# A change to a kernel

A Trainium2 kernel in Tile for eight cores. Each change is traced through the code before it is run; then its result is given, and at the end why.

## The inputs

From the reference program:

~~~python
D_MODEL = 1024
BATCH = 1
SEQ = 256
DEPTH = 2
N_MIXERS = 4
D_FF = 2816
N_MOD = 9
EPS = 1e-6
Q_BLOCK = 128
GRID_W = 64
POOL_WINDOWS = (2, 4, 8, 16)
N_POOL = len(POOL_WINDOWS)
POOL_GROUP = D_MODEL // N_POOL
DIFF_HEADS = 8
DIFF_HEAD_DIM = D_MODEL // DIFF_HEADS // 2
DIFF_V_DIM = 2 * DIFF_HEAD_DIM
ROPE_THETA = 500000.0
ROT_DIM = DIFF_HEAD_DIM // 4
GQA_HEADS = 8
GQA_KV_HEADS = 2
GQA_HEAD_DIM = D_MODEL // GQA_HEADS
GQA_GROUP = GQA_HEADS // GQA_KV_HEADS
GQA_Q_DIM = GQA_HEADS * GQA_HEAD_DIM
GQA_KV_DIM = GQA_KV_HEADS * GQA_HEAD_DIM
AXIAL_THETA = 10000.0
AXIAL_DIM = GQA_HEAD_DIM // 2
CONV_WIDTH = 3
kernel_name = "hybrid_interleaved_adaln_encoder"
_drawn_inputs = setup_float32
def setup_float32(seed: int = 0) -> dict:
    key = jax.random.key(0)
    ks = jax.random.split(key, 24)
    def nrm(k, shape, scale):
        return jax.random.normal(k, shape, jnp.float32) * scale
    D = D_MODEL
    return {
        "x": nrm(ks[0], (BATCH, SEQ, D), 1.0),
        "c": nrm(ks[1], (BATCH, D), 1.0),
        "mod_w": nrm(ks[2], (DEPTH, D, N_MOD * D), 0.5 * D ** -0.5),
        "mod_b": nrm(ks[3], (DEPTH, N_MOD * D), 0.02),
        "norm_g": 1.0 + nrm(ks[4], (DEPTH, 3, D), 0.1),
        "ffn_w_gu": nrm(ks[5], (DEPTH, 2, D, 2 * D_FF), D ** -0.5),
        "ffn_w_down": nrm(ks[6], (DEPTH, 2, D_FF, D), D_FF ** -0.5),
        "pool_w": nrm(ks[7], (N_POOL, POOL_GROUP, POOL_GROUP), POOL_GROUP ** -0.5),
        "pool_scale": 1.0 + nrm(ks[8], (D,), 0.1),
        "diff_w_qkv": nrm(ks[9], (D, 3 * D), D ** -0.5),
        "diff_lambda": nrm(ks[10], (4, DIFF_HEAD_DIM), 0.1),
        "diff_subln_g": 1.0 + nrm(ks[11], (DIFF_V_DIM,), 0.1),
        "diff_w_o": nrm(ks[12], (D, D), D ** -0.5),
        "gqa_w_qkv": nrm(ks[13], (D, GQA_Q_DIM + 2 * GQA_KV_DIM), D ** -0.5),
        "gqa_q_norm_g": 1.0 + nrm(ks[14], (GQA_HEAD_DIM,), 0.1),
        "gqa_k_norm_g": 1.0 + nrm(ks[15], (GQA_HEAD_DIM,), 0.1),
        "gqa_w_o": nrm(ks[16], (D, D), D ** -0.5),
        "conv_w_in": nrm(ks[17], (D, 3 * D), D ** -0.5),
        "conv_w": nrm(ks[18], (CONV_WIDTH, D), CONV_WIDTH ** -0.5),
        "conv_w_out": nrm(ks[19], (D, D), D ** -0.5),
        "final_g": 1.0 + nrm(ks[20], (D,), 0.1),
    }
def setup_float32(seed=0):
    import zlib
    import numpy as np
    out = dict(_drawn_inputs(seed))
    spreads = {}
    factors = {'diff_lambda': 2.956, 'diff_subln_g': 2.836}
    for name, (base, spread) in spreads.items():
        noise = np.random.default_rng([zlib.crc32(name.encode()), seed]).standard_normal(out[name].shape)
        drawn = base * np.exp(spread * noise) if base else spread * noise
        out[name] = __import__('jax').numpy.asarray(drawn.astype(out[name].dtype))
    for name, factor in factors.items():
        out[name] = (out[name] * factor).astype(out[name].dtype)
    return out
def setup_inputs():
    return {k: jnp.asarray(v).astype(jnp.bfloat16) for k, v in setup_float32(0).items()}
~~~

## The kernel

This version passes the check below.

~~~python
import math
import ml_dtypes
import numpy as np
import concourse.bass as bass
from concourse import mybir
F32 = mybir.dt.float32
BF = mybir.dt.bfloat16
I32 = mybir.dt.int32
ACTF = mybir.ActivationFunctionType
OP = mybir.AluOpType
AX = mybir.AxisListType
CORES = ("core_a", "core_b", "hbm")
EPS = 1e-6
FF = 352
LAM_INIT = 0.8 - 0.6 * math.exp(-0.3)
def input_shard_spec():
    return {
        "c": (None, CORES),
        "mod_w": (None, CORES, None),
        "ffn_w_down": (None, None, CORES, None),
        "diff_w_o": (CORES, None),
    }
def _tables():
    ident = np.eye(128, dtype=np.float32)
    rot = np.zeros((128, 128), np.float32)
    for b in (0, 64):
        for d in range(8):
            rot[b + d, b + d + 8] = -1.0
            rot[b + d + 8, b + d] = 1.0
    cb = np.concatenate([ident, rot.T, np.full((128, 128), 1.0 / 1024, np.float32),
                         np.full((128, 128), 1.0 / 128, np.float32), np.zeros((128, 256), np.float32)], axis=1)
    left = np.float32(EPS)
    for k in range(3):
        part = np.float32(ml_dtypes.bfloat16(left))
        cb[k, 512:640] = part
        left = np.float32(left - part)
    cb[0:3, 640:768] = 1.0
    inv = 1.0 / (500000.0 ** (np.arange(0, 16, 2, dtype=np.float64) / 16))
    ang = np.arange(256)[None, :] * inv[:, None]
    cs = np.ones((128, 256), np.float32)
    sn = np.zeros((128, 256), np.float32)
    for b in (0, 64):
        for h in (0, 8):
            cs[b + h:b + h + 8] = np.cos(ang)
            sn[b + h:b + h + 8] = np.sin(ang)
    rope = np.concatenate([cs, sn], axis=1)
    pool = np.zeros((8, 2, 96), np.float32)
    for r in range(8):
        for s in range(2):
            t = 128 * s + 16 * r + np.arange(16)
            for g, w in enumerate((2, 4, 8, 16)):
                cnt = np.clip(t + w // 2, 0, 256) - np.clip(t - w // 2, 0, 256)
                pool[r, s, g * 16:(g + 1) * 16] = 1.0 / cnt
            tw = 128 * s + 16 * r - 8 + np.arange(32)
            pool[r, s, 64:96] = (tw >= 0) & (tw < 256)
    pool = np.repeat(pool.reshape(8, 1, 192), 128, axis=1).reshape(1024, 192)
    return cb.astype(ml_dtypes.bfloat16), rope, np.ascontiguousarray(pool)
def kernel(tc, ins, outs):
    E = mybir.EngineType
    with tc.manual_schedule(engines={E.PE, E.DVE, E.Activation, E.Pool, E.SP}):
        _body(tc, ins, outs)
def _body(tc, ins, outs):
    nc = tc.nc
    v, sc, pe, gp = nc.vector, nc.scalar, nc.tensor, nc.gpsimd
    G = [list(range(8))]
    cb_np, rope_np, pool_np = _tables()
    cb_d = nc.inline_tensor(cb_np, name="cb_tab")
    rope_d = nc.inline_tensor(rope_np, name="rope_tab")
    pool_d = nc.inline_tensor(pool_np, name="pool_tab")
    with (
        tc.sbuf_pool(name="wt", bufs=1) as W,
        tc.sbuf_pool(name="wk", bufs=2) as K,
        tc.psum_pool(name="ps", bufs=3) as PS,
    ):
        def wt(shape, dt, name, tag=None):
            return W.tile(shape, dt, name=name, tag=tag or name)
        def ps_gu(shape=(128, 512), dt=F32):
            return PS.tile(list(shape), dt, name="gu", tag="gu", bufs=5)
        ps_y = ps_gu
        def ps_r(shape=(128, 512), dt=F32):
            return PS.tile(list(shape), dt, name="rd", tag="rd", bufs=1)
        x_sb = wt([128, 2, 1024], BF, "x_sb", "wg11")
        xn = wt([128, 2, 1024], BF, "xn", "wu11")
        xTp = wt([128, 8, 272], BF, "xTp", "wd11")
        h0 = wt([128, 8, 272], BF, "h0", "wqkv")
        c_sb = wt([128, 1], BF, "c_sb")
        lamb = wt([128, 256], BF, "lamb")
        cb = wt([128, 768], BF, "cb")
        tr1 = wt([128, 128], BF, "tr1")
        tr2 = wt([128, 128], BF, "tr2")
        poolt = wt([128, 192], F32, "poolt")
        subg = wt([128, 1], BF, "subg")
        MP = ((0, 16), (16, 8), (24, 24), (48, 24))
        modw = [[None] * 4, [None] * 4]
        wg = [[None, None], [None, None]]
        wu = [[None, None], [None, None]]
        wd = [[None, None], [None, None]]
        late = {}
        def q_mod(l, i):
            b, n = MP[i]
            modw[l][i] = t = wt([128, n * 128], BF, f"modw{l}{i}", f"modw{i}")
            h = n * 64 if n > 16 else n * 128
            for k in range(0, n * 128, h):
                yield h * 128 * 2 / 3.3e5, t[:, k:k + h], ins["mod_w"][l][:, b * 128 + k:b * 128 + k + h]
        def q_gu(l, j, which):
            src = ins["ffn_w_gu"][l][j].rearrange("(c p) f -> p c f", p=128)
            t = (wg, wu)[which]
            t[l][j] = wt([128, 8, FF], BF, f"w{which}{l}{j}", f"w{'gu'[which]}{l}{j}")
            for k, e in ((0, 4), (4, 8)) if (l, j, which) != (0, 0, 1) else ((0, 4), (4, 6), (6, 8)):
                yield 0.275 * (e - k), t[l][j][:, k:e, :], src[:, k:e, bass.ds(pid_s * FF + 2816 * which, FF)]
        def q_d(l, j):
            src = ins["ffn_w_down"][l][j]
            t = wd[l][j] = wt([128, 3, 1024], BF, f"wd{l}{j}")
            yield 1.56, t[:, 0:2, :], src[0:256, :].rearrange("(a p) d -> p a d", p=128)
            yield 0.6, t[0:96, 2, :], src[256:352, :]
        def q_small():
            yield 0.1, tr2[0:72, :], ins["mod_b"][1].rearrange("(b p) -> b p", p=128)
            yield 0.05, tr2[72:80, :], ins["pool_scale"].rearrange("(c p) -> c p", p=128)
            yield 0.05, tr2[80:88, :], ins["final_g"].rearrange("(c p) -> c p", p=128)
            yield 0.3, poolt[:], pool_d[bass.ds(pid_s * 128, 128), :]
            yield 0.2, lamb[:], ins["diff_lambda"].rearrange("a d -> (a d)").partition_broadcast(128)
            yield 0.1, subg[:], ins["diff_subln_g"].rearrange("(p a) -> p a", a=1)
        def q_pool():
            late["pw"] = t = wt([128, 8, 256], BF, "pw")
            yield 1.6, t[:], ins["pool_w"].rearrange("g (k p) e -> p (g k) e", p=128)
        def q_qkv():
            qsrc = ins["diff_w_qkv"].rearrange("(c p) f -> p c f", p=128)
            late["wqkv"] = t = wt([128, 8, 3, 128], BF, "wqkv")
            for i in range(3):
                yield 1.46, t[:, :, i, :], qsrc[:, :, bass.ds(pid_s * 128 + 1024 * i, 128)]
        def q_att():
            late["rope"] = t = wt([128, 512], F32, "rope")
            yield 0.8, t[:], rope_d[:, :]
            late["wo"] = t = wt([128, 1024], BF, "wo")
            yield 0.8, t[:], ins["diff_w_o"][:, :]
        def stream(*gens):
            for key, g in gens:
                for item in g:
                    yield key, item
                done.add(key)
        done = set()
        held = []
        def pull(gen, budget=1e9, until=None, gate=None):
            strict = isinstance(budget, tuple)
            if strict:
                budget = budget[0]
            while budget > 0 and (until is None or until not in done):
                got = held.pop() if held else next(gen, None)
                if got is None:
                    break
                if strict and got[1][0] > budget:
                    held.append(got)
                    break
                if until is not None and until in done:
                    held.append(got)
                    break
                _, (cost, o, i) = got
                ld = nc.sync.dma_start(out=o, in_=i)
                budget -= cost
                if gate is not None:
                    tc.add_manual_dep(ld.ins, gate.ins.name,
                                      mybir.DependencyInfo(mybir.DependencyClass.Sync, mybir.DependencyReason.DATA),
                                      reason="the send goes first")
        junk = wt([128, 2], F32, "junk")
        gp.memset(junk[:], 0.0)
        nc.sync.dma_start(out=x_sb[:, 0, :], in_=ins["x"][0][0:128, :])
        sc.dma_start(out=c_sb[:], in_=ins["c"].rearrange("a p -> p a"))
        nc.sync.dma_start(out=x_sb[:, 1, :], in_=ins["x"][0][128:256, :])
        sc.activation(out=junk[:], in_=junk[:], func=ACTF.Silu)
        pull(stream((None, q_mod(0, 0))))
        nc.sync.dma_start(out=cb[:], in_=cb_d[:, :])
        nc.sync.dma_start(out=tr1[0:72, :], in_=ins["mod_b"][0].rearrange("(b p) -> b p", p=128))
        nc.sync.dma_start(out=tr1[72:120, :], in_=ins["norm_g"].rearrange("l n (c p) -> (l n c) p", p=128))
        pid_s = nc.sync.partition_id()
        pid_v = nc.vector.partition_id()
        wu00 = q_gu(0, 0, 1)
        pull(stream(("wu00", wu00)), 1.5)
        rest = stream(("wu00", wu00), ("gu00", q_gu(0, 0, 0)), ("m01", q_mod(0, 1)), ("wd00", q_d(0, 0)), ("m02", q_mod(0, 2)),
                      ("small", q_small()),
                      ("m03", q_mod(0, 3)), ("pw", q_pool()), ("gu01", q_gu(0, 1, 1)), ("gu01", q_gu(0, 1, 0)),
                      ("wd01", q_d(0, 1)), ("m11", q_mod(1, 0)), ("m11", q_mod(1, 1)), ("m11", q_mod(1, 2)),
                      ("gu10", q_gu(1, 0, 1)), ("gu10", q_gu(1, 0, 0)), ("wd10", q_d(1, 0)),
                      ("qkv", q_qkv()), ("att", q_att()), ("m12", q_mod(1, 3)), ("gu11", q_gu(1, 1, 0)), ("gu11", q_gu(1, 1, 1)),
                      ("wd11", q_d(1, 1)), ("end", iter(())))
        ident = cb[:, 0:128]
        rotT = cb[:, 128:256]
        ones_d = cb[:, 256:384]
        ones_e = cb[:, 384:512]
        eps3 = cb[0:3, 512:640]
        one3 = cb[0:3, 640:768]
        m_in = [[wt([128, n], F32, f"m_in{i}") for i, (_, n) in enumerate(MP)]]
        m_out = [[wt([128, 8, n], F32, f"m_out{i}") for i, (_, n) in enumerate(MP)]]
        m_in1 = wt([128, 48], F32, "m_inL")
        m_out1 = wt([128, 8, 48], F32, "m_outL")
        m_in.append([None, None, None, wt([128, 24], F32, "m_inL2")])
        m_out.append([None, None, None, wt([128, 8, 24], F32, "m_outL2")])
        rs_w = [32, 16, 16, 16, 16]
        rs_out = [[wt([128, 8, 8, rs_w[i]], BF, f"rs{i}{s}") for s in range(2)] for i in range(5)]
        ag_out = [[wt([128, 8, 8, 16], BF, f"ag{i}{s}") for s in range(2)] for i in range(4)]
        fin_out = [[wt([128, 512], BF, f"fo{s}{h}") for h in range(2)] for s in range(2)]
        shared = [t[:] for a in fin_out + rs_out + ag_out + m_out + [[m_out1]] for t in a if t is not None]
        nsem = len(shared)
        with tc.collective(replica_groups=G, shared_outs=shared, sems=nsem) as cc:
            sems = list(cc.sems)
            def send(out, src, last, budget=0.0, until=None, **kw):
                s = sems.pop(0)
                inc = cc.remote_dma_broadcast_einops(out, src, remote_sem=s, **kw)
                pull(rest, budget, until, gate=last)
                cc.wait_inc(s, inc, acquire=[out])
            def gather(out, src, last, budget=0.0):
                send(out, src, last, repeat="R p c w -> S p R c w", budget=budget)
            def scatter(out, src, last, budget=4.6):
                send(out, src, last, rearrange="R p S c w -> S p R c w", budget=budget)
            def need(key):
                pull(rest, until=key)
            def rsqrt(out, m, between=None):
                w = m.shape[-1]
                n = m.shape[0]
                a = K.tile([n, w], F32, name="na_", tag=f"na{n}_{w}")
                v.tensor_scalar(out=out.bitcast(I32), in0=m.bitcast(I32), scalar1=-0.5, scalar2=1594953887.0,
                                op0=OP.mult, op1=OP.add)
                v.tensor_tensor(out=a[:], in0=out, in1=out, op=OP.mult)
                v.tensor_tensor(out=a[:], in0=a[:], in1=m, op=OP.mult)
                if between is not None:
                    between()
                v.scalar_tensor_tensor(out=a[:], in0=a[:], scalar=-2.25330509, in1=a[:], op0=OP.add, op1=OP.mult)
                v.scalar_tensor_tensor(out=out, in0=a[:], scalar=2.28251872, in1=out, op0=OP.add, op1=OP.mult)
            zt = wt([128, 512], BF, "zt")
            v.memset(zt[:], 0.0)
            cact = wt([128, 1], BF, "cact")
            sc.activation(out=cact[:], in_=c_sb[:], func=ACTF.Silu)
            def mod_all(l, parts, m_in, m_out, bank=ps_r, **kw):
                p = bank()
                n = 0
                for i in parts:
                    for b in range(MP[i][1]):
                        pe.matmul(p[:, n:n + 1], lhsT=modw[l][i][:, b * 128:(b + 1) * 128],
                                  rhs=cact[:], start=True, stop=True)
                        n += 1
                last = sc.activation(out=m_in[:], in_=p[:, 0:n], func=ACTF.Copy)
                send(m_out[:], m_in[:], last, repeat="R p b -> S p R b", **kw)
            def mod_part(l, i, **kw):
                mod_all(l, (i,), m_in[l][i], m_out[l][i], **kw)
            mod = [wt([128, 72], F32, f"mod{l}") for l in range(2)]
            def mod_done(l, i, e=None):
                e = e or v
                b0, n = MP[i] if l == 0 or i == 3 else (0, 48)
                mo = m_out[l][i] if l == 0 or i == 3 else m_out1
                if e is v:
                    v.tensor_reduce(out=mod[l][:, b0:b0 + n], in_=mo[:].rearrange("p r b -> p b r"),
                                    axis=AX.X, op=OP.add)
                else:
                    h = K.tile([128, 4, n], F32, name="mh", tag=f"mh{n}", bufs=1)
                    e.tensor_tensor(out=h[:], in0=mo[:, 0:4, :], in1=mo[:, 4:8, :], op=OP.add)
                    e.tensor_tensor(out=h[:, 0:2, :], in0=h[:, 0:2, :], in1=h[:, 2:4, :], op=OP.add)
                    e.tensor_tensor(out=mod[l][:, b0:b0 + n], in0=h[:, 0, :], in1=h[:, 1, :], op=OP.add)
                src = pt[l][:, b0:b0 + n]
                e.tensor_tensor(out=mod[l][:, b0:b0 + n], in0=mod[l][:, b0:b0 + n], in1=src, op=OP.add)
                todo = ((((make_A, 0),), ((make_G, 0),), ((make_G, 1), (make_A, 1)), ((make_A, 2), (make_G, 2))),
                        (((make_A, 0), (make_G, 0), (make_A, 1)), None, None, ((make_G, 1), (make_A, 2), (make_G, 2))))
                for f, k in todo[l][i]:
                    f(l, k, e)
            v.memset(xTp[:, :, 0:8], 0.0)
            v.memset(xTp[:, :, 264:272], 0.0)
            v.memset(h0[:, :, 0:8], 0.0)
            v.memset(h0[:, :, 264:272], 0.0)
            ss = wt([128, 2], F32, "ss")
            rst = wt([128, 2], F32, "rst")
            sh = wt([128, 2, 2], F32, "sh")
            for a in range(2):
                sc.activation(out=xn[:, a, 0:512], in_=x_sb[:, a, 0:512], func=ACTF.Square, accum_out=sh[:, 0, a:a + 1])
                v.scalar_tensor_tensor(out=xn[:, a, 512:1024], in0=x_sb[:, a, 512:1024], scalar=1.0,
                                       in1=x_sb[:, a, 512:1024], op0=OP.mult, op1=OP.mult,
                                       accum_out=sh[:, 1, a:a + 1])
            v.tensor_tensor(out=ss[:], in0=sh[:, 0, :], in1=sh[:, 1, :], op=OP.add)
            v.tensor_scalar(out=ss[:], in0=ss[:], scalar1=1.0 / 1024, scalar2=EPS, op0=OP.mult, op1=OP.add)
            rsqrt(rst[:], ss[:])
            for a in range(2):
                v.tensor_scalar(out=xn[:, a, :], in0=x_sb[:, a, :], scalar1=rst[:, a:a + 1], scalar2=None, op0=OP.mult)
            def warm(n, w=512):
                p = ps_gu()
                for _ in range(n):
                    pe.matmul(p[:, 0:w], lhsT=zt[:, 0:128], rhs=zt[:, 0:w], start=True, stop=True)
            def fill(n):
                p = ps_r()
                for _ in range(n):
                    pe.matmul(p[:, 0:512], lhsT=zt[:, 0:128], rhs=zt[:], start=True, stop=True)
            warm(8)
            mod_part(0, 0, budget=1e9, until="wd00")
            warm(4)
            pt = [wt([128, n], F32, f"pt{n}") for n in (120, 88)]
            def tabs(t, i, n):
                p = ps_r((128, 1024), BF)
                pe.transpose(p[:, 0:n], t[0:n, :], ident[0:n, 0:n])
                sc.activation(out=pt[i][:], in_=p[:, 0:n], func=ACTF.Copy)
            tabs(tr1, 0, 120)
            xnp = [ps_y((128, 4, 256), BF) for _ in range(2)]
            for a in range(2):
                for c in range(8):
                    pe.transpose(xnp[c // 4][:, c % 4, a * 128:(a + 1) * 128], xn[:, a, c * 128:(c + 1) * 128], ident)
            gT = [[pt[0][:, 72 + (l * 3 + n) * 8:72 + (l * 3 + n) * 8 + 8] for n in range(3)] for l in range(2)]
            pscale = pt[1][:, 72:80]
            fing = pt[1][:, 80:88]
            def blk(l, j):
                return mod[l][:, 8 * j:8 * j + 8]
            A = [[wt([128, 8], F32, f"A{l}{n}") for n in range(3)] for l in range(2)]
            B = [[blk(l, 3 * n) for n in range(3)] for l in range(2)]
            Gt = [[wt([128, 8], F32, f"G{l}{n}") for n in range(3)] for l in range(2)]
            def make_A(l, n, e):
                sc1 = blk(l, 3 * n + 1)
                if e is v:
                    v.scalar_tensor_tensor(out=A[l][n][:], in0=sc1, scalar=1.0, in1=gT[l][n], op0=OP.add, op1=OP.mult)
                else:
                    e.tensor_tensor(out=A[l][n][:], in0=sc1, in1=gT[l][n], op=OP.mult)
                    e.tensor_tensor(out=A[l][n][:], in0=A[l][n][:], in1=gT[l][n], op=OP.add)
            def make_G(l, n, e):
                g = blk(l, 3 * n + 2)
                if n == 1 and l == 0:
                    e.tensor_tensor(out=Gt[l][n][:], in0=g, in1=pscale, op=OP.mult)
                else:
                    e.tensor_scalar(out=Gt[l][n][:], in0=g, scalar1=0.5 if n != 1 else 1.0, scalar2=None, op0=OP.mult)
            xtp = [ps_y((128, 8, 128), BF) for _ in range(2)]
            for a in range(2):
                for c in range(8):
                    pe.transpose(xtp[a][:, c, :], x_sb[:, a, c * 128:(c + 1) * 128], ident)
            fill(3)
            mod_done(0, 0)
            def affine(eng, out, in_, a, b):
                if eng is sc:
                    sc.activation(out=out, in_=in_, func=ACTF.Identity, scale=a, bias=b)
                else:
                    v.tensor_scalar(out=out, in0=in_, scalar1=a, scalar2=b, op0=OP.mult, op1=OP.add)
            for lo, hi in ((0, 136), (136, 256)):
                for c in (0, 4, 1, 5, 2, 6, 3, 7):
                    affine((sc, v)[c // 4], h0[:, c, 8 + lo:8 + hi], xnp[c // 4][:, c % 4, lo:hi],
                           A[0][0][:, c:c + 1], B[0][0][:, c:c + 1])
            for a in range(2):
                v.tensor_copy(out=xTp[:, :, 8 + 128 * a:136 + 128 * a], in_=xtp[a][:])
            xw = [wt([128, 8, 32], BF, f"xw{s}") for s in range(2)]
            for s in range(2):
                v.tensor_copy(out=xw[s][:], in_=xTp[:, :, bass.ds(pid_v * 16 + 128 * s, 32)])
            def ffn_gen(hch, n, l, j, ns, i_rs, s, budget=4.6, acts=(0, 2), ahead=0, order=tuple(range(8)), ufirst=False):
                need(f"gu{l}{j}")
                hid = K.tile([128, 3, n], BF, name="hid", tag=f"hid{n}")
                need(f"wd{l}{j}")
                w = 32 if n == 144 else 16
                ys = K.tile([128, 8, 8, w], BF, name="ys", tag="ys")
                ps = {}
                def part(cp, fs, hs=(0, 1)):
                    if cp not in ps:
                        ps[cp] = ps_y()
                    for h in hs:
                        c = 2 * cp + h
                        for f in fs:
                            m = 96 if f == 2 else 128
                            pe.matmul(ps[cp][:, h * n:(h + 1) * n], lhsT=wd[l][j][0:m, f, c * 128:(c + 1) * 128],
                                      rhs=hid[0:m, f, :], start=f == 0, stop=f == 2, skip_group_check=True)
                def proj(p, k, f):
                    m = 96 if f == 2 else 128
                    for c in order:
                        pe.matmul(p[0:m, k * n:(k + 1) * n], lhsT=(wg, wu)[k][l][j][:, c, f * 128:f * 128 + m],
                                  rhs=hch(c), start=c == order[0], stop=c == order[7])
                banks = []
                if ufirst:
                    for f in range(3):
                        banks.append(ps_gu())
                        proj(banks[f], 1, f)
                        yield
                for f in range(3):
                    m = 96 if f == 2 else 128
                    p = banks[f] if ufirst else ps_gu()
                    ex = K.tile([128, n], F32, name="ex", tag="ex", bufs=3)
                    if not ufirst:
                        proj(p, 1, f)
                        yield
                    proj(p, 0, f)
                    sc.activation(out=ex[0:m, :], in_=p[0:m, 0:n], func=ACTF.Silu)
                    if f == 2:
                        for cp in range(ahead):
                            part(cp, (0, 1), (0,))
                    yield
                    v.tensor_tensor(out=hid[0:m, f, :], in0=ex[0:m, :], in1=p[0:m, n:2 * n], op=OP.mult)
                    yield
                for cp in range(4):
                    part(cp, (2,) if cp < ahead else (0, 1, 2), (0,))
                    part(cp, (0, 1, 2), (1,))
                    last = evac(cp in acts, ys, ps[cp], n, cp, Gt[l][ns], w)
                    if cp == 3:
                        scatter(rs_out[i_rs][s][:], ys[:], last, budget)
                    yield
            def evac(act, ys, p, n, cp, gate, w):
                src = p[:, 0:2 * n]
                if act:
                    for h in range(2):
                        c = 2 * cp + h
                        view = bass.AP(src.tensor, src.offset + h * n, [list(src.ap[0]), [16, 8], [1, w]])
                        last = sc.activation(out=ys[:, :, c, :], in_=view, func=ACTF.Copy, scale=gate[:, c:c + 1])
                    return last
                view = bass.AP(src.tensor, src.offset, [list(src.ap[0]), [16, 8], [n, 2], [1, w]])
                g = gate[:, 2 * cp:2 * cp + 2].unsqueeze(1).unsqueeze(3).to_broadcast([128, 8, 2, w])
                return v.tensor_tensor(out=ys[:, :, 2 * cp:2 * cp + 2, :], in0=view, in1=g, op=OP.mult)
            def reduce_psum(rs, w, extra=None, bank=ps_r):
                p = bank((128, 8, w))
                if extra is not None:
                    pe.matmul(p[:], lhsT=ident, rhs=extra, start=True, stop=False)
                for r in range(8):
                    pe.matmul(p[:], lhsT=ident, rhs=rs[:, r, :, :], start=r == 0 and extra is None, stop=r == 7)
                return p
            xps = [PS.tile([128, 8, 16], F32, name=f"xps{s}", tag=f"xps{s}", bufs=1) for s in range(2)]
            def seed(s, x):
                xh = K.tile([128, 8, 16], BF, name="xh", tag="xh")
                xl = K.tile([128, 8, 16], BF, name="xl", tag="xl")
                v.tensor_copy(out=xh[:], in_=x)
                v.tensor_tensor(out=xl[:], in0=x, in1=xh[:], op=OP.subtract)
                yield
                pe.matmul(xps[s][:], lhsT=ident, rhs=xh[:], start=True, stop=False)
                pe.matmul(xps[s][:], lhsT=ident, rhs=xl[:], start=False, stop=True)
            def reduce_add(rs, s):
                for r in range(8):
                    pe.matmul(xps[s][:], lhsT=ident, rhs=rs[:, r, :, :], start=False, stop=r == 7,
                              skip_group_check=True)
                return xps[s]
            def bc_c(t, w):
                return t.unsqueeze(2).to_broadcast([128, 8, w])
            hook = [None, None]
            def norm(x, w, a, b, out, sq_act=False):
                sq = K.tile([128, 8, w], BF, name="sq", tag=f"sq{w}")
                if sq_act:
                    sc.activation(out=sq[:], in_=x, func=ACTF.Square)
                else:
                    v.tensor_tensor(out=sq[:], in0=x, in1=x, op=OP.mult)
                xa = K.tile([128, 8, w], F32, name="xa", tag=f"xa{w}")
                v.tensor_tensor(out=xa[:], in0=x, in1=bc_c(a, w), op=OP.mult)
                yield
                p = ps_r((128, w))
                pe.matmul(p[:], lhsT=eps3, rhs=one3[:, 0:w], start=True, stop=False)
                for c in range(8):
                    pe.matmul(p[:], lhsT=ones_d, rhs=sq[:, c, :], start=False, stop=c == 7)
                r = K.tile([128, w], F32, name="rs", tag=f"rs{w}")
                rsqrt(r[:], p[:], lambda: hook[0] and hook[0]())
                yield
                rb = r[:].unsqueeze(1).to_broadcast([128, 8, w])
                if b is None:
                    return v.tensor_tensor(out=out, in0=xa[:], in1=rb, op=OP.mult)
                v.tensor_tensor(out=xa[:], in0=xa[:], in1=rb, op=OP.mult)
                if hook[1] is not None:
                    hook[1]()
                return v.tensor_tensor(out=out, in0=xa[:], in1=b, op=OP.add)
            def norm_gather(x, l, n, i, s, sq_act=False):
                h = K.tile([128, 8, 16], BF, name="hs", tag="hs", bufs=4)
                last = yield from norm(x, 16, A[l][n][:], bc_c(B[l][n], 16), h[:], sq_act)
                gather(ag_out[i][s][:], h[:], last, {(0, 0): 6.6, (2, 1): 1e9}.get((i, s), 0.0))
            def chain(i_rs, s, l, n, i):
                x = reduce_add(rs_out[i_rs][s], s)
                yield from norm_gather(x[:], l, n, i, s, True)
            def final_chain(s):
                x = reduce_add(rs_out[4][s], s)
                sq = K.tile([128, 8, 16], BF, name="sq", tag="sq16")
                sc.activation(out=sq[:], in_=x[:], func=ACTF.Square)
                h = K.tile([128, 8, 16], BF, name="hs", tag="hs", bufs=4)
                v.tensor_tensor(out=h[:], in0=x[:], in1=bc_c(fing, 16), op=OP.mult)
                yield
                pm = ps_r((16, 1))
                pe.matmul(pm[:], lhsT=one3[:, 0:16], rhs=eps3[:, 0:1], start=True, stop=False)
                for c in range(8):
                    pe.matmul(pm[:], lhsT=sq[:, c, :], rhs=ones_d[:, 0:1], start=False, stop=c == 7)
                p0, p1 = ps_gu((16, 4, 128), BF), ps_gu((16, 4, 128), BF)
                for c in range(8):
                    pe.transpose((p0, p1)[c // 4][:, c % 4, :], h[:, c, :], ident)
                r = K.tile([16, 1], F32, name="fr", tag="fr")
                sc.activation(out=r[:], in_=pm[:], func=ACTF.Sqrt)
                v.reciprocal(out=r[:], in_=r[:])
                yield
                ft = K.tile([16, 8, 128], BF, name="ft", tag="ys")
                f0, f1 = ft[:, 0:4, :], ft[:, 4:8, :]
                l1 = v.tensor_scalar(out=f1, in0=p1[:], scalar1=r[:], scalar2=None, op0=OP.mult)
                l0 = sc.activation(out=f0, in_=p0[:], func=ACTF.Copy, scale=r[:])
                for h, t, last in ((1, f1, l1), (0, f0, l0)):
                    send(fin_out[s][h][:], t.rearrange("p c d -> p (c d)"), last, repeat="R p f -> S (R p) f")
                for h in (1, 0):
                    (sc, nc.sync)[h].dma_start(out=outs[0][0][128 * s:128 * s + 128, 512 * h:512 * h + 512], in_=fin_out[s][h][:])
            pinv = [poolt[:, 96 * s:96 * s + 64].rearrange("p (g t) -> p g t", g=4) for s in range(2)]
            pmask = [poolt[:, 96 * s + 64:96 * s + 96] for s in range(2)]
            def pool_chain(s):
                pw = late["pw"]
                bm = wt([128, 8, 32], F32, f"bm{s}")
                v.tensor_tensor(out=bm[:], in0=bc_c(B[0][1], 32),
                                in1=pmask[s].unsqueeze(1).to_broadcast([128, 8, 32]), op=OP.mult)
                yield
                x1 = reduce_psum(rs_out[0][s], 32, xw[s][:], ps_gu)
                h = K.tile([128, 8, 32], F32, name="hw", tag="hw")
                xk = K.tile([128, 8, 16], F32, name="xk", tag="xk")
                g = norm(x1[:], 32, A[0][1][:], bm[:], h[:], sq_act=True)
                next(g)
                sc.activation(out=xk[:], in_=x1[:, :, 8:24], func=ACTF.Copy)
                yield
                yield from g
                yield
                t2 = K.tile([128, 8, 32], F32, name="t2", tag="t2")
                t4 = K.tile([128, 6, 32], F32, name="t4", tag="t4")
                t8 = K.tile([128, 4, 32], F32, name="t8", tag="t8")
                t16 = K.tile([128, 2, 16], F32, name="t16", tag="t16")
                v.tensor_tensor(out=t2[:, :, 1:32], in0=h[:, :, 0:31], in1=h[:, :, 1:32], op=OP.add)
                v.tensor_tensor(out=t4[:, :, 2:31], in0=t2[:, 2:8, 1:30], in1=t2[:, 2:8, 3:32], op=OP.add)
                yield
                v.tensor_tensor(out=t8[:, :, 4:29], in0=t4[:, 2:6, 2:27], in1=t4[:, 2:6, 6:31], op=OP.add)
                v.tensor_tensor(out=t16[:], in0=t8[:, 2:4, 4:20], in1=t8[:, 2:4, 12:28], op=OP.add)
                d = K.tile([128, 8, 16], F32, name="pd", tag="pd")
                parts = (t2[:, 0:2, 8:24], t4[:, 0:2, 8:24], t8[:, 0:2, 8:24], t16[:])
                for g in range(4):
                    v.tensor_tensor(out=d[:, 2 * g:2 * g + 2, :], in0=parts[g],
                                    in1=pinv[s][:, g, :].unsqueeze(1).to_broadcast([128, 2, 16]), op=OP.mult)
                db = K.tile([128, 8, 16], BF, name="pdb", tag="pdb")
                v.tensor_tensor(out=db[:], in0=d[:], in1=h[:, :, 8:24], op=OP.subtract)
                yield
                p = ps_gu((128, 8, 16))
                for g in range(4):
                    for e in range(2):
                        for k in range(2):
                            pe.matmul(p[:, 2 * g + e, :], lhsT=pw[:, 2 * g + k, e * 128:(e + 1) * 128],
                                      rhs=db[:, 2 * g + k, :], start=k == 0, stop=k == 1)
                x2 = K.tile([128, 8, 16], F32, name="x2", tag="x2")
                v.tensor_tensor(out=x2[:], in0=p[:], in1=bc_c(Gt[0][1][:], 16), op=OP.mult)
                v.tensor_tensor(out=x2[:], in0=x2[:], in1=xk[:], op=OP.add)
                yield from norm_gather(x2[:], 0, 2, 0, s)
                yield
                yield from seed(s, x2[:])
            def hcols(i, s):
                return lambda c: ag_out[i][s][:, :, c, :]
            def run(*order):
                for g in order:
                    if isinstance(g, int):
                        (fill if g > 0 else warm)(abs(g))
                    else:
                        next(g, None)
            def pair(f, ch, mid=None, done=None):
                run(f, f, f, f)
                if done is not None:
                    done()
                run(ch, f)
                hook[0] = lambda: run(f)
                run(ch)
                hook[0] = None
                run(f, f)
                later = mid() if mid is not None else None
                hook[1] = lambda: run(f)
                run(ch)
                hook[1] = None
                if later is not None:
                    later()
                for g in (ch, f):
                    for _ in g:
                        pass
                fill(2)
            fa = ffn_gen(lambda c: h0[:, c, 0:144], 144, 0, 0, 0, 0, 0, 0.0, order=(4, 5, 0, 6, 1, 7, 2, 3), ufirst=True)
            run(*[fa] * 3)
            mod_part(0, 1, budget=1e9, until="small")
            run(*[fa] * 4)
            mod_done(0, 1)
            run(*[fa] * 6)
            fb = ffn_gen(lambda c: h0[:, c, 128:272], 144, 0, 0, 0, 0, 1, 0.0, acts=(0, 1, 2, 3))
            run(*[fb] * 3)
            mod_part(0, 2, budget=5.5)
            tabs(tr2, 1, 88)
            run(*[fb] * 3)
            need("pw")
            pa, pb = pool_chain(0), pool_chain(1)
            mod_done(0, 2)
            run(pa, pa, fb, pa, fb, fb)
            need("m03")
            mod_part(0, 3, budget=2.0)
            run(*[fb] * 4)
            mod_done(0, 3, gp)
            run(2, pa, pa, pa, pa, pb, pa, -2, pa, pb, pb, pb)
            fa = ffn_gen(hcols(0, 0), 128, 0, 1, 2, 1, 0, 0.0, acts=(0, 1, 2))
            run(fa, fa, fa, pb, fa, fa, fa, fa, fa, fa, pb, fa, fa, pb, fa, fa, pb, pb, -2)
            need("m11")
            mod_all(1, (0, 1, 2), m_in1, m_out1, bank=ps_gu, budget=(6.0,))
            run(-3, pa, pa, pb, pb)
            mod_done(1, 0, gp)
            pair(ffn_gen(hcols(0, 1), 128, 0, 1, 2, 1, 1, (4.3,), ahead=4), chain(1, 0, 1, 0, 1))
            pair(ffn_gen(hcols(1, 0), 128, 1, 0, 0, 2, 0, (4.3,), ahead=4), chain(1, 1, 1, 0, 1))
            lprod = K.tile([128, 2, 64], F32, name="lprod")
            lsum = K.tile([128, 2], F32, name="lsum")
            lexp = K.tile([128, 2], F32, name="lexp")
            nlam = wt([128, 1], F32, "nlam")
            lv = lamb[:].rearrange("p (a b d) -> p a b d", a=2, b=2)
            v.tensor_tensor(out=lprod[:], in0=lv[:, :, 0, :], in1=lv[:, :, 1, :], op=OP.mult)
            v.tensor_reduce(out=lsum[:], in_=lprod[:], axis=AX.X, op=OP.add)
            qz = [wt([128, 2, 128], BF, f"qz{s}") for s in range(2)]
            kz = wt([128, 256], BF, "kz")
            vz = [wt([128, 128], BF, f"vz{s}") for s in range(2)]
            gsub = wt([128, 1], F32, "gsub")
            v.tensor_scalar(out=gsub[:], in0=subg[:], scalar1=1.0 - LAM_INIT, scalar2=None, op0=OP.mult)
            for s in range(2):
                v.memset(qz[s][:], 0.0)
            pair(ffn_gen(hcols(1, 1), 128, 1, 0, 0, 2, 1, (2.6,), ahead=4), chain(2, 0, 1, 1, 2))
            need("att")
            wqkv, rope, wo = late["wqkv"], late["rope"], late["wo"]
            wos = wt([128, 1024], BF, "wos", "wo_s")
            sc.activation(out=lexp[:], in_=lsum[:], func=ACTF.Exp)
            def qkv(s):
                hc = hcols(2, s)
                cs = rope[:, s * 128:s * 128 + 128]
                sn = rope[:, 256 + s * 128:256 + s * 128 + 128]
                def proj(i):
                    p = ps_gu()
                    for c in range(8):
                        pe.matmul(p[:, 0:128], lhsT=wqkv[:, c, i, :], rhs=hc(c), start=c == 0, stop=c == 7)
                    return p
                def rot(src):
                    p = ps_gu((128, 128))
                    pe.matmul(p[:], lhsT=rotT, rhs=src[:], start=True, stop=True)
                    return p
                def tmp(i):
                    return K.tile([128, 128], F32, name=f"qt{i}", tag=f"qt{i}", bufs=4)
                pk = proj(1)
                kk = K.tile([128, 128], BF, name="qk", tag="qk1")
                v.tensor_copy(out=kk[:], in_=pk[:, 0:128])
                pq = proj(0)
                qq = K.tile([128, 128], BF, name="qk", tag="qk0")
                sc.activation(out=qq[:], in_=pq[:, 0:128], func=ACTF.Copy, scale=0.125)
                pr = rot(kk)
                t1, t2 = tmp(1), tmp(2)
                v.tensor_tensor(out=t1[:], in0=kk[:], in1=cs, op=OP.mult)
                v.tensor_tensor(out=t2[:], in0=pr[:], in1=sn, op=OP.mult)
                v.tensor_tensor(out=kz[:, s * 128:s * 128 + 128], in0=t1[:], in1=t2[:], op=OP.add)
                yield
                pv = proj(2)
                vt = K.tile([128, 128], BF, name="vt", tag="vt")
                sc.activation(out=vt[:], in_=pv[:, 0:128], func=ACTF.Copy)
                yield
                pr = rot(qq)
                t1, t2 = tmp(1), tmp(2)
                v.tensor_tensor(out=t1[:], in0=qq[:], in1=cs, op=OP.mult)
                v.tensor_tensor(out=t2[:], in0=pr[:], in1=sn, op=OP.mult)
                yield
                for h in range(2):
                    q = slice(64 * h, 64 * h + 64)
                    v.tensor_tensor(out=qz[s][q, h, :], in0=t1[q, :], in1=t2[q, :], op=OP.add)
                yield
                pvt = ps_y((128, 128), BF)
                pe.transpose(pvt[:], vt[:], ident)
                sc.activation(out=vz[s][:], in_=pvt[:], func=ACTF.Copy)
            def attend(s):
                p = [ps_gu((128, 256)) for _ in range(2)]
                for h in range(2):
                    pe.matmul(p[h][:], lhsT=qz[s][:, h, :], rhs=kz[:], start=True, stop=True)
                yield
                nm = [K.tile([128, 1], F32, name="nm", tag=f"nm{h}") for h in range(2)]
                for h in range(2):
                    v.tensor_reduce(out=nm[h][:], in_=p[h][:], axis=AX.X, op=OP.max, negate=True)
                yield
                P = [K.tile([128, 256], BF, name="P", tag=f"P{h}") for h in range(2)]
                sm = [K.tile([128, 1], F32, name="sm", tag=f"sm{h}") for h in range(2)]
                for h in range(2):
                    sc.activation(out=P[h][:], in_=p[h][:], func=ACTF.Exp, bias=nm[h][:], accum_out=sm[h][:])
                yield
                dg = [K.tile([128, 128], BF, name="dg", tag=f"dg{h}") for h in range(2)]
                for h in range(2):
                    rc = K.tile([128, 1], F32, name="rc", tag=f"rc{h}")
                    v.reciprocal(out=rc[:], in_=sm[h][:])
                    if h == 0:
                        v.tensor_scalar(out=dg[0][:], in0=ident, scalar1=rc[:], scalar2=None, op0=OP.mult)
                    else:
                        v.tensor_scalar(out=dg[1][:], in0=ident, scalar1=rc[:], scalar2=nlam[:], op0=OP.mult, op1=OP.mult)
                yield
                pa = ps_gu((128, 2, 128))
                for k in range(2):
                    for h in range(2):
                        pe.matmul(pa[:, k, :], lhsT=P[h][:, k * 128:(k + 1) * 128], rhs=dg[h][:], start=h == 0, stop=h == 1)
                aT = K.tile([128, 2, 128], BF, name="aT", tag="aT")
                v.tensor_copy(out=aT[:], in_=pa[:])
                yield
                po = ps_gu((128, 128))
                for k in range(2):
                    pe.matmul(po[:], lhsT=aT[:, k, :], rhs=vz[k][:], start=k == 0, stop=k == 1)
                oq = K.tile([128, 128], F32, name="oq", tag="oq")
                so = K.tile([128, 1], F32, name="so", tag="so")
                sc.activation(out=oq[:], in_=po[:], func=ACTF.Square, accum_out=so[:])
                yield
                ro = K.tile([128, 1], F32, name="ro", tag="ro")
                v.tensor_scalar(out=so[:], in0=so[:], scalar1=1.0 / 128, scalar2=EPS, op0=OP.mult, op1=OP.add)
                rsqrt(ro[:], so[:], lambda: hook[0] and hook[0]())
                on = K.tile([128, 128], BF, name="on", tag="on")
                v.tensor_scalar(out=on[:], in0=po[:], scalar1=ro[:], scalar2=None, op0=OP.mult)
                yield
                pt_ = ps_r((128, 128), BF)
                pe.transpose(pt_[:], on[:], ident)
                onT = K.tile([128, 128], BF, name="onT", tag="onT")
                sc.activation(out=onT[:], in_=pt_[:], func=ACTF.Copy)
                yield
                y = K.tile([128, 8, 8, 16], BF, name="ys", tag="ys")
                for cp in (1, 0, 3, 2):
                    p = (ps_y, ps_gu)[cp % 2]()
                    for h in range(2):
                        c = 2 * cp + h
                        pe.matmul(p[:, h * 128:(h + 1) * 128], lhsT=wos[:, c * 128:(c + 1) * 128], rhs=onT[:], start=True, stop=True)
                    last = evac(cp in (0, 2), y, p, 128, cp, Gt[1][1], 16)
                scatter(rs_out[3][s][:], y[:], last, 0.0)
            qa = qkv(0)
            cb2 = chain(2, 1, 1, 1, 2)
            run(qa, cb2, qa)
            run(cb2, cb2, qa, qa, qa)
            need("m12")
            mod_part(1, 3)
            run(cb2)
            v.tensor_scalar(out=wos[:], in0=wo[:], scalar1=gsub[:], scalar2=None, op0=OP.mult)
            v.tensor_tensor(out=nlam[:], in0=lexp[:, 1:2], in1=lexp[:, 0:1], op=OP.subtract)
            v.tensor_scalar(out=nlam[:], in0=nlam[:], scalar1=-LAM_INIT, scalar2=None, op0=OP.add)
            mod_done(1, 3, gp)
            warm(5)
            qb = qkv(1)
            run(qb, qb, qb)
            aa, ab = attend(0), attend(1)
            run(aa, 3, aa, qb, aa, ab, qb, 3, aa, ab, ab, aa, 1, ab, aa, 2)
            hook[0] = lambda: run(ab)
            run(aa)
            hook[0] = None
            run(1, ab, 1, aa, -1)
            run(ab)
            run(aa, -3, ab, -2, ab)
            ca = chain(3, 0, 1, 2, 3)
            cb2 = chain(3, 1, 1, 2, 3)
            run(1, ca)
            sc.activation(out=junk[:], in_=nlam[:].to_broadcast([128, 2]), func=ACTF.Silu)
            warm(1)
            run(ca, ca, ca)
            warm(1)
            run(cb2)
            warm(1)
            run(cb2, cb2, cb2)
            fa = ffn_gen(hcols(3, 0), 128, 1, 1, 2, 4, 0, 0.0)
            warm(3)
            for _ in fa:
                pass
            fb = ffn_gen(hcols(3, 1), 128, 1, 1, 2, 4, 1, 0.0)
            fin = final_chain(0)
            run(*[fb] * 9)
            sc.activation(out=junk[:], in_=junk[:], func=ACTF.Sqrt, scale=0.0)
            run(fb, fb, fb, fb, fb, fin, fin, fin, fin)
            for _ in final_chain(1):
                pass
~~~

## The check

Each version is built for the chip and then run in the instruction-level simulator with its race detector on. The run must end, and the outputs must be finite and agree with the reference within bounds. A version can fail by a data race, a semaphore race, a deadlock, NaN or inf, wrong values, a read of memory that it has not written, or a refusal by the build. The simulator fills memory that was never written with NaN and refuses most reads of bytes that still belong to an earlier tile. Tile gives a tile its slot at its first write; tiles of one tag take their slots in the order in which the code first writes them, while other ready work may be reordered; a deadlock over slots is found when the kernel is built.

## Change 1, to the kernel above

~~~diff
--- before.py
+++ after.py
@@ -560,7 +560,7 @@
             run(*[fa] * 6)
             fb = ffn_gen(lambda c: h0[:, c, 128:272], 144, 0, 0, 0, 0, 1, 0.0, acts=(0, 1, 2, 3))
             run(*[fb] * 3)
-            mod_part(0, 2, budget=5.5)
+            mod_part(0, 2, budget=(5.2,))
             tabs(tr2, 1, 88)
             run(*[fb] * 3)
             need("pw")
@@ -571,13 +571,13 @@
             mod_part(0, 3, budget=2.0)
             run(*[fb] * 4)
             mod_done(0, 3, gp)
-            run(2, pa, pa, pa, pa, pb, pa, -2, pa, pb, pb, pb)
+            run(2, pa, pa, pa, pa, -3, pa, -3, pa, pb, pb, -2, pb, -1, pb)
             fa = ffn_gen(hcols(0, 0), 128, 0, 1, 2, 1, 0, 0.0, acts=(0, 1, 2))
             run(fa, fa, fa, pb, fa, fa, fa, fa, fa, fa, pb, fa, fa, pb, fa, fa, pb, pb, -2)
             need("m11")
             mod_all(1, (0, 1, 2), m_in1, m_out1, bank=ps_gu, budget=(6.0,))
             run(-3, pa, pa, pb, pb)
-            mod_done(1, 0, gp)
+            mod_done(1, 0)
             pair(ffn_gen(hcols(0, 1), 128, 0, 1, 2, 1, 1, (4.3,), ahead=4), chain(1, 0, 1, 0, 1))
             pair(ffn_gen(hcols(1, 0), 128, 1, 0, 0, 2, 0, (4.3,), ahead=4), chain(1, 1, 1, 0, 1))
             lprod = K.tile([128, 2, 64], F32, name="lprod")
~~~

### Trace

1. Hunks. (a) `mod_part(0, 2, budget=5.5)` becomes `budget=(5.2,)`: the strict path of `pull`, affecting which `rest` loads go out here, and `held`. (b) The pool `run` gets `-3, -3, -2, -1` (tag "gu" PSUM, `zt` matmuls) and moves one `pb`. (c) `mod_done(1, 0, gp)` becomes `mod_done(1, 0)`: the reduction of `m_out1`, writing `mod[1]`, `A[1]`, `G1`, moves to `nc.vector`.

2. Hunk (a), state on entry. `mod_part(0, 1, budget=1e9, until="small")` stops once "small" is in `done`, which happens on fetching the first m03 item, so `held` = [m03 first half]. Costs ahead: m03 two halves of 1536·256/3.3e5 = 1.1916; pw 1.6; gu01 up, two of 0.275·4 = 1.1; gu01 gate, two of 1.1; wd01 1.56 and 0.6; `q_mod(1,0)` 1.5888 (n = 16, one piece); `q_mod(1,1)` 0.7944; `q_mod(1,2)` two of 1.1916.

3. Before the change: 5.5 − 2.383 − 1.6 − 1.1 = 0.417, still positive, so the second up half went out too. After: 5.2 − 2.383 − 1.6 − 1.1 = 0.117; the second up half costs 1.1 > 0.117, so `held.append(got)` and break. `held.pop()` returns it later, so nothing is lost. Every later budget simply starts one item behind.

4. Next pulls. `need("pw")` and `need("m03")` find their keys in `done`. `mod_part(0, 3, budget=2.0)`: before, both gate halves went out. Now the up half goes (0.9 left), then the first gate half (−0.2), and the loop stops. Fetching that gate half added "gu01" to `done`, because `done.add(key)` runs as each generator ends and two generators carry that key. Is the second gate half missing when `fa` runs with `hcols(0, 0)`? `need("gu01")` would no longer fetch it.

5. The gather of `pool_chain(0)` has `(0, 0): 6.6`. Resumptions of `pa`: the gather is in the ninth. The earlier `run(pa, pa, fb, pa, ...)` gives three; the new line gives 4 + 1 + 1 = 6. So it falls inside hunk (b)'s run, ahead of `fa`, and the second gate half is fetched first. That question closes: `wg[0][1]` is whole, and `wd01` comes right after it.

6. Spend that 6.6. Before: 1.56 + 0.6 + 1.589 + 0.794 + 1.192 = 5.734, leaving 0.866, so the last `q_mod(1,2)` half also went. After: 6.6 − 1.1 = 5.5; −2.16 = 3.34; −1.589 = 1.751; −0.794 = 0.957; −1.192 = −0.235. The loop stops with the second half of `modw[1][2]`, columns 1536 to 3071, not issued.

7. Does anything fetch it before `mod_all(1, (0, 1, 2), ...)`? The `pb` gather is key (0, 1), budget 0.0. `fa`'s scatter has 0.0. `need("gu01")` and `need("wd01")` are already satisfied. `need("m11")`: three generators share "m11", and the key entered `done` when `q_mod(1,0)` ended, on fetching the `q_mod(1,1)` item. `until not in done` is false, so the call pulls nothing.

8. `mod_all` then runs `lhsT=modw[l][i][:, b * 128:(b + 1) * 128]` for i = 2, b = 0..23. Trips b = 0 to 11 read the loaded columns 0..1535; trip b = 12 reads 1536..1663, which no earlier instruction has written under this tile. Tag "modw2" was held by `modw[0][2]`, so those bytes carry its data. The missing DMA is issued only by `send`'s `pull(rest, (6.0,), ...)`, coming after these matmuls in the code and gated on `last`. It cannot be the writer for this read.

9. Hunk (b): `pb` resumptions are four before and after. `warm` allocates one "gu" bank per call and only writes it; the `p` of `pool_chain` is written and read within one resumption. No hazard follows from these lines.

10. Hunk (c): with `e is v`, `tensor_reduce` takes `m_out1` as "p b r" into `mod[1][:, 0:48]`, F32 in SBUF, legal on the Vector engine; `todo[1][0]` calls `make_A` and `make_G` with `v`, whose branch exists. `pt[0][:, 0:48]` comes from `tabs(tr1, ...)`. It closes.

11. Weighing: one fault, fixed by build-time arithmetic and hence present on every schedule. The forecast is that the matmuls of `mod_all` for part 2 of layer 1, from b = 12, read a half of `modw[1][2]` that was never loaded, and the run is refused there.

Verdict before the run: it reads memory that it has not written, or goes out of bounds (chance of passing: 3 in 100).

### Result

The version read memory that it had not written, or went out of bounds.

~~~text
concourse.bass_interp.WorkerFailure: Worker process crashed during simulation: 1 (exit code 1), 2 (exit code 1), 3 (exit code 1), 4 (exit code 1), 5 (exit code 1), 6 (exit code 1), 7 (exit code 1), 8 (exit code 1)
Worker 1 raised RuntimeError: Attempt to read data for sbuf tensor modw12_745 (id: 119) accessed memory that's potentially conflicting with
- modw02_235 (line 76, id: 65)
~~~

## Trying a fix

Steps 6 to 8 found it. The message's modw12_745 is `modw[1][2]`, and modw02_235 (line 76, id 65) is `modw[0][2]`, the earlier tile of tag "modw2". All eight workers failed, as build-time arithmetic implies; `budget=(5.2,)` set it off. The repair makes "m11" mean all three loads; "gu01", "gu10" and "gu11" carry the same slip and are mended too.

~~~diff
--- before.py
+++ after.py
@@ -178,8 +178,8 @@
         rest = stream(("wu00", wu00), ("gu00", q_gu(0, 0, 0)), ("m01", q_mod(0, 1)), ("wd00", q_d(0, 0)), ("m02", q_mod(0, 2)),
                       ("small", q_small()),
-                      ("m03", q_mod(0, 3)), ("pw", q_pool()), ("gu01", q_gu(0, 1, 1)), ("gu01", q_gu(0, 1, 0)),
-                      ("wd01", q_d(0, 1)), ("m11", q_mod(1, 0)), ("m11", q_mod(1, 1)), ("m11", q_mod(1, 2)),
-                      ("gu10", q_gu(1, 0, 1)), ("gu10", q_gu(1, 0, 0)), ("wd10", q_d(1, 0)),
-                      ("qkv", q_qkv()), ("att", q_att()), ("m12", q_mod(1, 3)), ("gu11", q_gu(1, 1, 0)), ("gu11", q_gu(1, 1, 1)),
+                      ("m03", q_mod(0, 3)), ("pw", q_pool()), (None, q_gu(0, 1, 1)), ("gu01", q_gu(0, 1, 0)),
+                      ("wd01", q_d(0, 1)), (None, q_mod(1, 0)), (None, q_mod(1, 1)), ("m11", q_mod(1, 2)),
+                      (None, q_gu(1, 0, 1)), ("gu10", q_gu(1, 0, 0)), ("wd10", q_d(1, 0)),
+                      ("qkv", q_qkv()), ("att", q_att()), ("m12", q_mod(1, 3)), (None, q_gu(1, 1, 0)), ("gu11", q_gu(1, 1, 1)),
                       ("wd11", q_d(1, 1)), ("end", iter(())))
         ident = cb[:, 0:128]
~~~

`need("m11")` now issues the second half of `modw[1][2]` before `mod_all` and holds the first gu10 item, so later budgets start where they did before the change. The load waits for earlier matmuls on `modw[0][2]`. No tile, semaphore or send is added. The remaining risk is a second fault in the extra `warm` calls or in the move of `mod_done(1, 0)` to `nc.vector`; neither shows one, so a pass is expected. Chance of passing: 91 in 100.

The patched version passed the check.

The pass confirms that `need("m11")` now supplies the missing half; the patched version was not run on a chip. It cures the fault and keeps all three hunks, giving up only the running of that load behind the `mod_all` send. The pool fills and the Vector reduction passed together, not alone. The new keys for gu01, gu10 and gu11 guard against budgets that this run does not set.

## Why change 1 failed

The deciding rule is in the code: `done.add(key)` runs as each generator ends, so a shared key counts as done at its first generator's end. In the passing kernel the budget alone protected these reads: 0.865 was left, and a plain budget issues the next item while anything above zero is left. A chip would be harmed: the late load is gated on `last`, so the matmuls use old layer 0 weights (not run).

The trace in hindsight. The forecast was right, and steps 6 to 8 decided it. Three details are false, none deciding. Step 3, "Every later budget simply starts one item behind": after the second pair's (4.3,) the failing version has `wo` next, where the passing kernel has the second half of `q_mod(1, 3)`, two items on. Step 6, "= 5.734, leaving 0.866": the terms add to 5.735 and leave 0.865. Step 10, "`pt[0][:, 0:48]` comes from `tabs(tr1, ...)`": with l = 1, `src = pt[l][:, b0:b0 + n]` is `pt[1]`, filled by `tabs(tr2, 1, 88)`; that call stands earlier, so the access still closes. The pass of the patched version bears out the conclusions of steps 9 and 10 in the simulator.

To carry over. When a change lowers a prefetch budget, replay the queue item by item up to each `need`, and check whether its key is marked done by the last generator that carries it or already by the first.
